# A change to a kernel

A Trainium2 kernel in raw Bass. Each change is traced through the code before it is run; then its result is given, and at the end why.

## The inputs

From the reference program:

~~~python
D_MODEL = 1024
BATCH = 1
SEQ = 256
DEPTH = 2
D_MIX = D_MODEL
N_MIXERS = 4
GROUP_W = D_MIX // N_MIXERS
MLA_HEADS = 4
MLA_V = GROUP_W // MLA_HEADS
MLA_NOPE = MLA_V
MLA_ROPE = MLA_NOPE // 2
MLA_Q_RANK = D_MODEL // 4
MLA_KV_RANK = D_MODEL // 8
ROPE_THETA = 10000.0
MAX_START = 4096
CONV_CH = GROUP_W
CONV_K = 3
GMLP_GROUPS = 4
GMLP_CHUNK = 128
NSA_HEADS = 4
NSA_DH = GROUP_W // NSA_HEADS
CMP_LEN = 32
CMP_STRIDE = 16
CMP_HIDDEN = 4 * NSA_DH
SEL_LEN = 64
N_SELECT = 16
WINDOW = 512
Q_BLOCK = 128
FORCE_SCORE = 1e4
D_FF = 7 * D_MODEL // 2
N_EXPERTS = 8
TOP_K = 2
EPS = 1e-6
NEG = -1e30
IN_SIZES = (MLA_Q_RANK, MLA_KV_RANK, MLA_ROPE,
            CONV_CH, CONV_CH, CONV_CH,
            GROUP_W, GROUP_W,
            NSA_HEADS * NSA_DH,
            NSA_DH, NSA_DH, NSA_DH, NSA_DH, NSA_DH, NSA_DH,
            NSA_HEADS * 3)
D_IN = sum(IN_SIZES)
kernel_name = 'hybrid_mla_conv_gmlp_nsa_moe'
~~~

The reference program's inputs, by name, type and shape:

~~~text
x: float32 [1, 256, 1024]
positions: int32 [1, 256]
attn_norm: float32 [2, 1024]
w_in: float32 [2, 1024, 2348]
mla_q_norm: float32 [2, 256]
mla_w_uq: float32 [2, 256, 384]
mla_kv_norm: float32 [2, 128]
mla_w_ukv: float32 [2, 128, 512]
conv_w: float32 [2, 3, 256]
gmlp_ln: float32 [2, 256]
gmlp_w_s: float32 [2, 4, 128, 128]
gmlp_b_s: float32 [2, 4, 128]
nsa_pe_k: float32 [2, 32, 64]
nsa_w1_k: float32 [2, 2048, 256]
nsa_w2_k: float32 [2, 256, 64]
nsa_pe_v: float32 [2, 32, 64]
nsa_w1_v: float32 [2, 2048, 256]
nsa_w2_v: float32 [2, 256, 64]
group_norm: float32 [2, 4, 256]
w_o: float32 [2, 1024, 1024]
ffn_norm: float32 [2, 1024]
dense_w_gate: float32 [1, 1024, 3584]
dense_w_up: float32 [1, 1024, 3584]
dense_w_down: float32 [1, 3584, 1024]
moe_router: float32 [1, 1024, 8]
moe_w_gate: float32 [1, 8, 1024, 3584]
moe_w_up: float32 [1, 8, 1024, 3584]
moe_w_down: float32 [1, 8, 3584, 1024]
final_norm: float32 [1024]
~~~

## The kernel

This version passes the check below. Parts that the changes do not touch are left out, as marked.

~~~python
from contextlib import ExitStack
import concourse.bass as bass
from concourse import mybir
ALU = mybir.AluOpType
ACT = mybir.ActivationFunctionType
F32 = mybir.dt.float32
F32R = mybir.dt.float32r
I32 = mybir.dt.int32
AX_X = mybir.AxisListType.X
P = 128
EPS = 1e-6
NEG = -1e30
TINY = 1.2e-38
NOPE, ROPE, HEADS = 64, 32, 4
QK = NOPE + ROPE
HALF = ROPE // 2
# ... lines 17 to 24 left out
W = 512
RING = 3
PARTS = 3
def hybrid_trunk(nc, x, positions, rope_inv, attn_norm, w_in, mla_q_norm, mla_w_uq, mla_kv_norm, mla_w_ukv,
# ... lines 29 to 31 left out
    _, SEQ, D = x.shape
    L = attn_norm.shape[0]
    NB = SEQ // P
    KT = D // P
# ... lines 36 to 38 left out
    E = moe_w_gate.shape[1]
# ... lines 40 to 49 left out
    NIN = len(IN_CHUNKS)
    MIX = NIN + 4
    assert MIX % RING == 0
    ORDER = [(0, 0, 0), (0, 0, 1), (1, 0, 0), (1, 0, 1)]
# ... lines 54 to 56 left out
    PIECES = len(ORDER)
# ... lines 58 to 63 left out
    SLOTS, FEW = P, P // 2
# ... lines 65 to 69 left out
    MAX_OVER = 2 * SEQ // (SLOTS + 1)
# ... lines 71 to 87 left out
    MOE_ORDER = []
# ... lines 89 to 93 left out
    NMOE = len(MOE_ORDER)
    EXTRA = NMOE - E * PIECES
    MOE_AT = {piece: j for j, piece in enumerate(MOE_ORDER)}
# ... lines 97 to 112 left out
        return sum((FEW if NARROW[i] else SLOTS) for i in range(a))
# ... lines 114 to 123 left out
    with ExitStack() as ctx:
        def sb(name, shape, dt=F32):
            return ctx.enter_context(nc.sbuf_tensor(name, shape, dt))
        def sem(name):
            return ctx.enter_context(nc.semaphore(name))
        bank = [ctx.enter_context(nc.psum_tensor(f"bank{i}", [P, W], F32)) for i in range(8)]
        with nc.sbuf_tensor("ring_l", [P, RING, KT * W], F32R) as ring_l:
            pass
        ring = sb("ring", [P, RING, KT * W])
        with nc.sbuf_tensor("more", [P, KT * W // 2], F32) as more:
            pass
        with nc.sbuf_tensor("more_l", [P, KT * W // 2], F32R) as more_l:
# ... lines 136 to 138 left out
        with nc.sbuf_tensor("most", [P, 2, KT * W // 2], F32) as most:
            pass
        with nc.sbuf_tensor("most_l", [P, 2, KT * W // 2], F32R) as most_l:
# ... lines 142 to 150 left out
        with nc.sbuf_tensor("wo_a", [P, 2, W], F32R) as wo_a:
            pass
        gel = tsb("gel", [P, NB, 2 * GW])
        with nc.sbuf_tensor("low_2", [P, 1, SEQ], F32R) as low_2:
            pass
        conv_u = tsb("conv_u", [P, NB, GW])
        with nc.sbuf_tensor("rt", [P, 4, NB, HEADS + 1, HALF], F32) as rt:
            pass
        conv_k = tsb("conv_k", [P, 3, NB, GW])
        with nc.sbuf_tensor("mask_r", [P, 3, P], F32R) as mask_r:
# ... lines 161 to 171 left out
        with nc.sbuf_tensor("low_01", [P, 2, SEQ], F32R) as low_01:
            pass
        nkT = tsb("nkT", [P, 2, SEQ])
        with nc.sbuf_tensor("wo_b", [P, 2, W], F32R) as wo_b:
# ... lines 176 to 179 left out
        with nc.sbuf_tensor("wo_f", [P, 2, W], F32R) as wo_f:
            pass
        prob = tsb("prob", [P, 2, W])
        with nc.sbuf_tensor("wo_e", [P, 2, W], F32R) as wo_e:
            pass
        probT = tsb("probT", [P, 2, W])
        with nc.sbuf_tensor("low_67", [P, 2, SEQ], F32R) as low_67:
# ... lines 187 to 195 left out
        with nc.sbuf_tensor("fetch", [P, 2 * NB, D], F32) as fetch:
            pass
        part_h = sb("part_h", [P, PARTS, KT * W // 2], F32R)
        with nc.sbuf_tensor("part_in", [P, PARTS, KT * W // 2], F32) as part_in:
            pass
        part_l = sb("part_l", [P, PARTS, KT * W // 2], F32R)
        xh = sb("xh", [P, KT, SEQ], F32R)
        xl = sb("xl", [P, KT, SEQ], F32R)
        with nc.sbuf_tensor("hTn", [P, 2 * W], F32) as hTn:
            pass
        with nc.sbuf_tensor("once_h", [P, 2, KT * W // 2], F32) as once_h:
            pass
        with nc.sbuf_tensor("once_hl", [P, 2, KT * W // 2], F32R) as once_hl:
            pass
# ... lines 210 to 212 left out
        xn = sb("xn", [P, KT, FEW])
# ... lines 214 to 219 stand in the diff
        q5 = xs_flat[:, 0:nq5].rearrange("p (b h d) -> p b h d", b=NB, h=HEADS + 1)
        kk = xs_flat[:, nq5:nq5 + nkk].rearrange("p (b h d) -> p b h d", b=NB, h=HEADS)
        with nc.sbuf_tensor("pxh", [P, KT, SEQ], F32R) as pxh:
            pass
        xT = sb("xT", [P, KT, SEQ])
        with nc.sbuf_tensor("once_y", [P, KT * W // 2], F32) as once_y:
            pass
        with nc.sbuf_tensor("once_yl", [P, KT * W // 2], F32R) as once_yl:
            pass
        y = sb("y", [P, NB, D])
        vv = y[:, :, 3 * GW:].rearrange("p b (h d) -> p b h d", h=HEADS)
        ws_raw = y[:, 0, :].rearrange("p (g j) -> p g j", g=L * 4)
# ... lines 232 to 250 stand in the diff
        ang = sb("ang", [P, NB, HALF])
# ... lines 252 to 262 stand in the diff
        vcd = sb("vcd", [P, HEADS * DH])
        sc = sb("sc", [P, NB * HEADS, 16])
# ... lines 265 to 270 stand in the diff
        gexp = sb("gexp", [P, NB, HEADS * 3])
# ... lines 272 to 274 left out
        rs = sb("rs", [P, 16])
# ... lines 276 to 278 left out
        above = sb("above", [P, NB, E])
        oh = sb("oh", [P, 2, NB, E])
        top = sb("top", [P, 2, NB])
# ... lines 282 to 287 stand in the diff
        rank_key = sb("rank_key", [P, E])
# ... lines 289 to 311 left out
        lgT = ggT[:, :, :].rearrange("p b t -> p (b t)")
# ... lines 313 to 315 left out
        kgate = sb("kgate", [P, 2, NB])
# ... lines 317 to 328 stand in the diff
        s_xh = sem("ffn_rows_high")
# ... lines 330 to 342 left out
        s_achain = sem("scalar_chain")
# ... lines 344 to 350 stand in the diff
        s_hb = sem("residual_block_ready")
        s_hms = sem("block_mean_square")
        s_hrs = sem("block_scale")
        s_yg = sem("gmlp_out")
        s_ym = sem("mla_out")
        s_xp = sem("rows_turned_in_psum")
# ... lines 357 to 399 left out
        s_oc = sem("compressed_out")
# ... lines 401 to 417 left out
        s_hid = sem("hidden_ready")
# ... lines 419 to 431 stand in the diff
        s_xep = sem("expert_rows_in_psum")
# ... lines 433 to 452 left out
        m_ye = sem("moe_out_ready")
# ... lines 454 to 460 stand in the diff
        def columns(name, i):
            c = row_at[name] + i
            return cols[:, c:c + 1]
# ... lines 464 to 469 left out
        def piece_ready(eng, f, j):
            r = j % (2 * RING)
            if isinstance(f, int):
                eng.wait_ge(landed[r], f * (16 * DENSE_ROUNDS) + 16 * (j // (2 * RING) + 1))
                return
            slot = RING_SLOTS[r]
            moe_loads = (NMOE - EXTRA_PIECES - slot + MOE_SLOTS - 1) // MOE_SLOTS
            eng.wait_ge(landed[r], (f - (E + 1)) * (16 * DENSE_ROUNDS)
                        + 16 * (DENSE_ROUNDS + moe_loads + j // (2 * RING) + 1))
        def used_before(f):
            return f * PIECES if isinstance(f, int) else f * PIECES + EXTRA
        def splits_before(g, n):
            return n if isinstance(g, int) else g * PIECES + (MORE_SPLITS + n)
        def past(eng, signal, value):
            if not (isinstance(value, int) and value <= 0):
                eng.wait_ge(signal, value)
# ... lines 486 to 502 stand in the diff
            PLACE.append(("once", ONCE_AT.index(j)) if j in ONCE_AT else
                         ("slot", j - sum(a < j for a in ONCE_AT)))
        FIRST_IN = {i: j for j, (kind, i) in enumerate(PLACE) if kind == "slot"}
        def moe_place(j):
            return PLACE[j] if j < len(PLACE) else ("slot", (j - EXTRA_PIECES) % MOE_SLOTS)
        def moe_in(j):
            kind, i = moe_place(j)
            return MOE_IN[i] if kind == "slot" else ONCE_IN[i]
# ... lines 511 to 516 left out
        RING_SLOTS = list(range(RING_AT, RING_AT + 2)) + list(range(REST_AT, REST_AT + 2 * RING - 2))
        def moe_landed(eng, j):
            kind, slot = moe_place(j)
# ... lines 520 to 524 left out
            eng.wait_ge(MOE_LANDED[slot], 16 * (rounds + load + 1))
# ... lines 526 to 551 left out
        def quarter_in_psum(eng, m, part, half):
            if half < halves(m) - 1:
                eng.wait_ge(m_qp, 2 * (turns_before(m) - m) + part * (halves(m) - 1) + half + 1)
            else:
                eng.wait_ge(s_used, PIECES + last_piece(part, m) + 1)
# ... lines 557 to 563 left out
        for e, m in GATHER_STEP.items():
            if e == 1:
                GATHER_AT[MOE_AT[1, m, 4]] = (e, 0)
            elif NARROW[e]:
                GATHER_AT[last_piece(1, m)] = (e, 0)
            else:
                GATHER_AT[MOE_AT[1, m, 1]], GATHER_AT[MOE_AT[1, m, 3]] = (e, 0), (e, 1)
        SLOTS_AT = {MOE_AT[1, 0, 0]: 1}
# ... lines 572 to 577 stand in the diff
        ROWS_KNOWN_AT = MOE_AT[1, 9, 2]
        assert not STEP_NARROW[GATES_STEP - 1] and GATES_STEP not in GATHER_STEP.values()
# ... lines 580 to 586 left out
        def gather_bank(e, r):
            return bank[6 + r if e == 0 else 7 if e == 1 else 6]
# ... lines 589 to 635 left out
        XB = KT // 2
# ... lines 637 to 639 left out
        def _(sp):
            def reader(q):
                l, j = divmod(q, MIX)
                if j < NIN:
                    return s_inl, MIX_SPLITS * l + 2 * (j + 1)
                if j < NIN + 2:
                    return s_hp, 2 * l + j - NIN + 1
                return s_wo, 7 * l + 4 + (j - NIN - 2)
            def load(q, dst, src):
                l, j = divmod(q, MIX)
                if j >= RING:
                    sp.wait_ge(*reader(q - RING))
                elif l:
                    sp.wait_ge(s_hi, PIECES - 2 * RING + 2 * (j + 1))
                    sp.wait_ge(s_lo, PIECES - 2 * RING + 2 * (j + 1))
                sp.dma_start(dst, src).then_inc(loaded[q % RING], 16)
            def tiled(q):
                return wtile[q % RING].rearrange("p (k n) -> p k n", k=KT)
            def load_mixer(l):
                q = chunk_mix[l]
                for j, (c, n) in enumerate(IN_CHUNKS):
                    if l == 0 and j == 1:
                        sp.wait_ge(s_rows, 16 * len(row_loads))
                    if l == 0 and j == RING:
                        for dst, src in small_loads:
                            sp.dma_start(dst, src).then_inc(s_small, 16)
                    src = w_in[l, :, c:c + n].rearrange("(k p) n -> p k n", p=P)
                    if q == 0:
                        sp.dma_start(half_chunk(0, 0, n), src[:, 0:KT // 2, :]).then_inc(s_first, 16)
                        sp.dma_start(half_chunk(0, 1, n), src[:, KT // 2:, :]).then_inc(loaded[0], 16)
# ... lines 670 to 679 left out
            def load_ffn(f, l, wg, wu, wd, g=0):
                for j, (part, n, hh) in enumerate(ORDER):
                    if j < 2 * RING:
                        sp.wait_ge(*reader(MIX * (l + 1) - RING + j // 2))
                    if j < 2 * RING and not isinstance(f, int):
                        sp.wait_ge(s_used, used_before(f))
                    past(sp, s_hi, splits_before(g, j - 2 * RING + 1))
                    past(sp, s_lo, splits_before(g, j - 2 * RING + 1))
                    if part < 2:
                        src = (wg, wu)[part][hh * D // 2:(hh + 1) * D // 2, n * W:(n + 1) * W]
# ... lines 690 to 693 left out
                    sp.dma_start(piece_in[j % (2 * RING)].rearrange("p (k n) -> p k n", k=k),
                                 src.rearrange("(k p) n -> p k n", p=P)).then_inc(landed[j % (2 * RING)], 16)
            def load_experts():
                expert = [0] * E
                for j, (part, m, i) in enumerate(MOE_ORDER):
# ... lines 699 to 705 stand in the diff
                        sp.wait_ge(s_used, PIECES + moe_before(j) + 1)
# ... lines 707 to 712 stand in the diff
                        sp.wait_ge(s_yg, L)
                    elif slot == 2:
                        sp.wait_ge(s_qp, NB * L)
                    elif slot == RING_AT:
                        sp.wait_ge(*reader(MIX * L - RING))
                    elif slot == RING_AT + 2:
# ... lines 719 to 725 stand in the diff
                        sp.wait_ge(s_lp, 1)
                    w = (moe_w_gate, moe_w_up, moe_w_down)[part]
                    w = w[0, bass.ds(expert[a], 1), :, :].rearrange("o k n -> (o k) n") if a else w[0, 0]
                    if part < 2:
                        k, wide = 1, n
                        src = w[i * P:(i + 1) * P, c:c + n]
# ... lines 732 to 737 stand in the diff
                load_ffn(f, L - 1, *(w[0, bass.ds(e, 1), :, :].rearrange("o k n -> (o k) n")
                                     for w in (moe_w_gate, moe_w_up, moe_w_down)), g)
            for b in range(NB):
                sp.dma_start(h[:, b, :], x[0, b * P:(b + 1) * P, :]).then_inc(s_x[b], 16)
            sp.wait_ge(s_zero, 1)
            for dst, src in row_loads[1::2]:
                sp.dma_start(dst, src).then_inc(s_rows, 16)
            load_mixer(0)
            load_ffn(0, 0, dense_w_gate[0], dense_w_up[0], dense_w_down[0])
            load_mixer(1)
# ... lines 748 to 753 stand in the diff
                    load_moe(e, i + (E + 1), i + (E + 1 - NARROWS))
            for i, (b, c, n) in enumerate(OUT_PARTS):
                sp.wait_ge(s_y, 2 * L + i + 1)
                sp.dma_start(out[0, b * P:(b + 1) * P, c:c + n], xs[:, b, c:c + n]).then_inc(s_out, 16)
            sp.wait_ge(s_out, 16 * len(OUT_PARTS))
        @block.gpsimd
        def _(pool):
            pc_n = [0]
            def link(ins):
                pc_n[0] += 1
                ins.then_inc(s_pchain, 1)
                pool.wait_ge(s_pchain, pc_n[0])
# ... lines 766 to 796 left out
            pool.tensor_copy(iota_s[:, :], iota_i[:, :]).then_inc(s_const, 1)
            def root(src, dst, n, signal):
                link(pool.tensor_scalar(src, src, EPS, None, ALU.add))
                pool.tensor_tensor(dst, src, neghalf[:, 0:n], ALU.pow).then_inc(signal, 1)
            for l in range(L):
# ... lines 802 to 812 left out
                for i, (g, n) in enumerate(((1, 2 * NB), (0, NB), (3, NB))):
                    c = 8 + NB * g
                    pool.wait_ge(s_gms, 3 * l + i + 1)
                    root(ms[:, c:c + n], rs[:, c:c + n], n, s_gsc)
                for b in range(NB):
                    pool.wait_ge(s_hms, NB * l + b + 1)
                    root(ms[:, b:b + 1], rs[:, b:b + 1], 1, s_hrs)
            for e in range(E - 1):
                pool.wait_ge(m_ye, e + 1)
                if NARROW[e]:
                    for side in range(2):
                        pool.dma_start(parked[rows_before(e):rows_before(e + 1), side * W:(side + 1) * W],
                                       ye[side * FEW:(side + 1) * FEW, 0:W]).then_inc(m_park, 16)
# ... lines 826 to 832 stand in the diff
                                        in_offset=bass.IndirectOffsetOnAxis(ap=krow[:, k, b:b + 1], axis=0)
                                        ).then_inc(m_fetch[n], 16)
            pool.wait_ge(s_h, 2 * L)
            root(ms[:, 0:NB], rs[:, 0:NB], NB, s_rs)
        @block.tensor
        def _(pe):
            def mm(o, lhsT, rhs, start, stop):
                return nc.tensor.matmul(o, lhsT, rhs, start=start, stop=stop)
            def turn(o, src, n=P):
                return nc.tensor.transpose(o, src, ident[0:n, 0:n])
            def turn_residual(b, half, banks):
                for k in range(KT // 2 * half, KT // 2 * (half + 1)):
                    i = turn(bank[banks[k // 2]][:, (k % 2) * SEQ + b * P:(k % 2) * SEQ + (b + 1) * P],
                             h[:, b, k * P:(k + 1) * P])
                    if k % 2 and b == NB - 1:
                        i.then_inc(s_xp, 1)
# ... lines 849 to 898 left out
            def project(l):
                for j, (c, n) in enumerate(IN_CHUNKS):
# ... lines 901 to 904 left out
                    for hh in range(2):
# ... lines 906 to 918 left out
                        for b in range(NB):
# ... lines 920 to 923 left out
                            for k in range(0 if p else 2, KT // 2):
                                kk_ = KT // 2 * hh + k
# ... lines 926 to 1021 left out
            def compressed_values(l):
# ... lines 1023 to 1025 left out
                i.then_inc(s_oc, 1)
# ... lines 1027 to 1103 left out
            def turn_group(l, g):
# ... lines 1105 to 1115 left out
                i.then_inc(s_xp, 1)
# ... lines 1117 to 1139 left out
            def ffn(f, blocks, c=0, g=0):
# ... lines 1141 to 1146 left out
                def piece(j):
# ... lines 1148 to 1179 left out
                    last.then_inc(s_used, 1)
                for j in range(PIECES - 2):
# ... lines 1182 to 1185 left out
                    if blocks == 2 and j == PIECES - 4:
                        turn_hidden(FS - 1)
                if blocks != 2:
                    turn_hidden(FS - 1)
                piece(PIECES - 2)
# ... lines 1191 to 1196 stand in the diff
                                  gm[:, b, :], b == 0, b == NB - 1)
                last.then_inc(s_xep, 1)
# ... lines 1199 to 1215 left out
                    ffn(0, 2)
# ... lines 1217 to 1223 stand in the diff
                pe.wait_ge(s_xTv if i % 2 else s_xTa, t + 2 * (i // 2 + 1))
                for k in (2 * i, 2 * i + 1):
                    c = 32 * (k % 4)
                    last = mm(bank[0][c:c + 32, 0:SEQ], w_r4[:, k, :], xT[:, k, :],
                              k < 4, k >= 4)
                if i == 1:
# ... lines 1230 to 1245 stand in the diff
                pe.wait_ge(s_ye, m + 1)
                for b in range(NB):
                    for half in range(2):
                        last = mm(bank[6 - 2 * b + half][:, :], ggT[:, b, :], ye[:, half * W:(half + 1) * W],
                                  True, True)
# ... lines 1251 to 1264 stand in the diff
                m = GATHER_STEP[e]
                if r == 0:
# ... lines 1267 to 1269 left out
                elif r == 1:
                    pe.wait_ge(m_xl, rounds_before(e, low=True) + 1)
                elif NARROW[e]:
                    pe.wait_ge(m_xl, rounds_before(e, low=True))
                else:
                    pe.wait_ge(m_hTl, turns_before(m, low=True))
# ... lines 1276 to 1289 stand in the diff
                pe.wait_ge(m_gm, NB + E - 1)
# ... lines 1291 to 1294 left out
            def scatter_last(r):
                half, b = divmod(r, 2)
                rows = slice(half * FEW, (half + 1) * FEW)
# ... lines 1298 to 1300 left out
                mm(bank[(6, 7, 4, 5)[r]][:, :], ggT[rows, b, :], ye[rows, 0:W], True, True).then_inc(m_ysp, 1)
# ... lines 1302 to 1323 left out
            def narrow_piece(j):
                part, m, i = MOE_ORDER[j]
                (e, chunk), n = STEPS[m], STEP_CHUNK[m][1]
                wide = n // 2
# ... lines 1328 to 1341 left out
                else:
# ... lines 1343 to 1347 left out
                    for k in range(2):
                        for side in range(2):
                            kk_, at_ = 2 * i + k, k * D + side * W
# ... lines 1351 to 1354 left out
                last.then_inc(s_used, 1)
            def moe_piece(j):
# ... lines 1357 to 1363 left out
                pe.wait_ge(s_lo, PIECES + WIDE_N[j] + 1)
# ... lines 1365 to 1378 left out
                else:
# ... lines 1380 to 1383 left out
                    for side in range(2):
                        for k in range(2):
                            kk_, at_ = 2 * i + k, k * D + side * W
# ... lines 1387 to 1390 left out
                last.then_inc(s_used, 1)
# ... lines 1392 to 1403 left out
            pe.wait_ge(s_over, 1)
            n_over = pe.value_load(over_i[0:1, 0:1], min_val=0, max_val=MAX_OVER)
# ... lines 1406 to 1415 left out
        def _(act):
# ... lines 1417 to 1419 left out
            def copy(dst, src, scale=1.0):
                return nc.scalar.activation(dst, src, ACT.Copy, scale=scale)
# ... lines 1422 to 1435 left out
            def turned(t):
                for k in (0, 4):
                    act.wait_ge(s_xp, XB * t + k // 2 + 1)
                    copy(xT[:, k:k + 2, :].rearrange("p k t -> p (k t)"),
                         bank[FFN_BANK[k // 2]][:, :]).then_inc(s_xTa, 2)
            def split(f, j):
                piece_ready(act, f, j)
                past(act, s_used, used_before(f) + (j - PARTS + 1))
                copy(part_h[:, j % PARTS, :], piece_in[j % (2 * RING)]).then_inc(s_hi, 1)
            def split_moe(j):
                n = WIDE_N[j]
                moe_landed(act, j)
                act.wait_ge(s_used, PIECES + (WIDE_J[n - PARTS] if n >= PARTS else n - PARTS) + 1)
                own = piece_width(j)
                copy(part_h[:, n % PARTS, 0:own], moe_in(j)[:, 0:own]).then_inc(s_hi, 1)
            def in_high(l, p):
# ... lines 1452 to 1461 left out
                elif l and not hh:
                    act.wait_ge(s_used, PIECES)
# ... lines 1464 to 1476 left out
            def group_out(l, g):
                act.wait_ge(s_xp, XB * (3 * l + 1) + TURN_PLACE[g] + 1)
# ... lines 1479 to 1487 left out
            copy(cols[:, :], bank[7][:, 0:P]).then_inc(s_cols, 1)
            act.wait_ge(s_cols, 1)
            for l in range(L):
                if l:
                    first_high(l)
                for k in range(KT):
                    if k % 2 == 0:
                        act.wait_ge(s_xp, XB * 3 * l + k // 2 + 1)
# ... lines 1496 to 1508 left out
                for j, (c, n) in enumerate(IN_CHUNKS):
# ... lines 1510 to 1514 left out
                    copy(proj[:, 0, c:c + n], bank[4 + (NB * j) % 4][:, 0:n], rs[:, 0:1]).then_inc(s_pea, 1)
# ... lines 1516 to 1524 left out
                    if j == NIN - 3:
# ... lines 1526 to 1528 left out
                        copy(cT[:, 2, :], bank[3][:, 0:SEQ], columns("kv", l)).then_inc(s_cT, 1)
# ... lines 1530 to 1627 left out
                def block_squares(b):
                    act.wait_ge(s_hb, 4 * l + 2 * b + 2)
                    square(h[:, b, :], D ** -0.5, ms[:, b:b + 1])
                    squares_done(s_hms)
                if l:
# ... lines 1633 to 1643 stand in the diff
                            act.wait_ge(s_xp, XB * 2 + k // 2 + 1)
                        copy(xh[:, k, :], bank[FFN_BANK[k // 2]][:, (k % 2) * SEQ:(k % 2 + 1) * SEQ],
# ... lines 1646 to 1648 left out
                    def ffn(f, blocks, c=0):
                        def silu(n):
                            act.wait_ge(s_used, used_before(f) + (AT[0, n, 1] + 1))
                            past(act, s_hid, c * FS + n)
                            if blocks == 2:
                                act.wait_ge(s_hrs, NB)
# ... lines 1655 to 1668 left out
            def rows_from(m):
                act.wait_ge(s_used, m * PIECES + ((E + 2) * PIECES + EXTRA))
# ... lines 1671 to 1681 left out
            def rows_high(e, r):
# ... lines 1683 to 1689 left out
                for k in range(KT // 2):
                    kk_ = KT // 2 * r + k
# ... lines 1692 to 1708 left out
            def moe_out(e):
                act.wait_ge(s_used, PIECES + last_piece(2, END_OF[e]) + 1)
# ... lines 1711 to 1743 left out
            act.wait_ge(s_over, 1)
            n_over = act.value_load(over_i[0:1, 0:1], min_val=0, max_val=MAX_OVER)
# ... lines 1746 to 1759 left out
        def _(dve):
            ch = [0]
            def link(ins):
                ch[0] += 1
                ins.then_inc(s_chain, 1)
                dve.wait_ge(s_chain, ch[0])
            def tt(o, a, b, op):
                return nc.vector.tensor_tensor(o, a, b, op)
            def ts(o, a, s1, s2, op0, op1=None):
                if op1 is None:
                    return nc.vector.tensor_scalar(o, a, s1, None, op0)
                return nc.vector.tensor_scalar(o, a, s1, s2, op0, op1)
# ... lines 1772 to 1782 left out
            def split_moe(j):
                n = WIDE_N[j]
                dve.wait_ge(s_hi, PIECES + n + 1)
                own = piece_width(j)
                tt(moe_low(j)[:, 0:own], moe_in(j)[:, 0:own],
                   part_h[:, n % PARTS, 0:own].bitcast(F32), ALU.subtract).then_inc(s_lo, 1)
# ... lines 1789 to 1804 left out
            def group_out(l, g, b):
                dve.wait_ge(s_xp, XB * (3 * l + 1) + TURN_PLACE[g] + 1)
# ... lines 1807 to 1816 left out
            def output_low(l, pairs):
                for j, g in pairs:
                    slot = (chunk_mix[l] + NIN + 2 + j) % RING
# ... lines 1820 to 1822 left out
            def turned(t):
                for k in (2, 6):
                    dve.wait_ge(s_xp, XB * t + k // 2 + 1)
                    nc.vector.tensor_copy(xT[:, k:k + 2, :].rearrange("p k t -> p (k t)"),
                                          bank[FFN_BANK[k // 2]][:, :]).then_inc(s_xTv, 2)
            for l in range(L):
# ... lines 1829 to 1842 left out
                for j, (c, n) in enumerate(IN_CHUNKS):
# ... lines 1844 to 1852 left out
                    if j == 1:
                        dve.wait_ge(s_crs, l + 1)
                        for b in range(NB):
                            ts(cn[:, b, 0:QR], proj[:, b, CQ:CQ + QR], rs[:, 2 + b:3 + b], None, ALU.mult)
                            i = ts(cn[:, b, QR:], proj[:, b, CKV:CKV + KVR], rs[:, 4 + b:5 + b], None, ALU.mult)
                        i.then_inc(s_cn, 1)
                    if j == NIN - 3:
                        dve.wait_ge(s_pea, NIN * l + j + 1)
                        dve.wait_ge(s_pev, NIN * l + j + 1)
                        if l == 0:
                            dve.wait_ge(s_small, SMALL)
                            c_ = row_at["ffn"] + KT * (L - 1)
# ... lines 1865 to 1871 stand in the diff
                            i = tt(conv_k[:, k, :, :], conv_u[:, :, :], w, ALU.mult)
                        i.then_inc(s_cu, 1)
                        if l == 0:
                            link(nc.vector.tensor_copy(pos_f[:, :], pos_i[:, :]))
                            for b in range(NB):
                                link(ts(ang[:, b, :], inv[:, :], pos_f[:, b:b + 1], None, ALU.mult))
                            link(ts(turns[:, :, :], ang[:, :, :], 0.15915494309189535, ROUND_MAGIC, ALU.mult, ALU.add))
                            link(ts(turns[:, :, :], turns[:, :, :], -ROUND_MAGIC, None, ALU.add))
                            for part in (TWO_PI_HI, TWO_PI_LO):
                                link(ts(sin_t[:, :, :], turns[:, :, :], part, None, ALU.mult))
# ... lines 1882 to 1886 left out
                            ts(ang[:, :, :], ang[:, :, :], PI_SAFE, -PI_SAFE, ALU.min, ALU.max).then_inc(s_ang, 1)
# ... lines 1888 to 1948 left out
                for n in range(NU):
# ... lines 1950 to 1976 left out
                    if n == 5:
# ... lines 1978 to 1984 left out
                        dve.wait_ge(s_xp, XB * (3 * l + 1))
# ... lines 1986 to 2028 left out
                dve.wait_ge(s_oc, l + 1)
# ... lines 2030 to 2058 left out
                else:
# ... lines 2060 to 2067 left out
                    def ffn(f, blocks, c=0, g=0):
                        def product(n):
                            dve.wait_ge(s_sg, c * FS + (n + 1))
                            dve.wait_ge(s_used, used_before(f) + (AT[1, n, 1] + 1))
# ... lines 2072 to 2090 left out
                    for b in range(NB):
                        for half in range(2):
                            if b and half:
                                dve.wait_ge(s_used, PIECES)
# ... lines 2095 to 2098 left out
                    dve.wait_ge(s_hd, 2 * NB)
                    dve.sem_inc(s_h, 1)
# ... lines 2101 to 2107 stand in the diff
            dve.wait_ge(s_lp, 2)
            link(nc.vector.tensor_copy(lg[:, :, :].rearrange("p b e -> p (b e)"), bank[1][:, 0:NB * E]))
# ... lines 2110 to 2112 left out
            link(i)
            for b in range(NB):
# ... lines 2115 to 2121 stand in the diff
                link(i)
                for k in range(2):
# ... lines 2124 to 2126 left out
                dve.wait_ge(s_hrs, NB * L)
                tt(gd[:, 0, :], gd[:, 0, :], rs[:, 0:NB], ALU.mult).then_inc(s_lm, 1)
# ... lines 2129 to 2136 left out
            def first_slots():
                dve.wait_ge(s_rk, 1)
# ... lines 2139 to 2142 left out
            def slots(n, key, done, sides):
                n = n - 1
                ts(eqm[:, :], key, cnt[:, 0:1], None, ALU.is_equal).then_inc(s_col, 1)
# ... lines 2146 to 2148 left out
                ts(cnt[:, 0:1], cnt[:, 0:1], 1.0, None, ALU.add).then_inc(s_col, 1)
# ... lines 2150 to 2179 left out
            def moe_rows_low(e, r):
                dve.wait_ge(m_xe, rounds_before(e) + r + 1)
                side = WIDE_AT.index(e) % 2
                for k in range(KT // 2):
                    kk_, cs = KT // 2 * r + k, slice(side * P, (side + 1) * P)
# ... lines 2185 to 2199 left out
            def token_rows():
# ... lines 2201 to 2206 left out
                link(tt(kval[:, :, :], row_base[:, None, :].to_broadcast(wide), rsg[:, 0], ALU.add))
                for k in range(2):
                    tt(ksel[:, k], oh[:, k], keep[:, :, :], ALU.mult)
                link(ts(rt_a[:, :, :], oh[:, 0], 0.0, None, ALU.is_gt))
                for k in range(2):
                    if k:
                        link(ts(rt_a[:, :, :], oh[:, 1], 0.0, None, ALU.is_gt))
                    link(nc.vector.tensor_reduce(kgate[:, k, :], ksel[:, k], AX_X, ALU.add))
# ... lines 2215 to 2224 stand in the diff
            def add_last(r):
                dve.wait_ge(m_ysp, r + 1)
# ... lines 2227 to 2229 left out
            def expert_order():
                square = [P, E, E]
                dve.wait_ge(s_rk, 2)
# ... lines 2233 to 2246 left out
                nc.vector.tensor_copy(order_i[:, :], order_f[:, :]).then_inc(s_sel, 1)
# ... lines 2248 to 2254 left out
            def crowded():
# ... lines 2256 to 2266 left out
                nc.vector.tensor_copy(over_i[:, :], over_f[:, :]).then_inc(s_over, 1)
# ... lines 2268 to 2294 left out
            dve.wait_ge(s_over, 1)
            n_over = dve.value_load(over_i[0:1, 0:1], min_val=0, max_val=MAX_OVER)
# ... lines 2297 to 2310 left out
            for b, c, n in OUT_PARTS:
                nc.vector.scalar_tensor_tensor(out=xs[:, b, c:c + n], in0=h[:, b, c:c + n], scalar=rs[:, b:b + 1],
                                               in1=fin_row[:, c:c + n], op0=ALU.mult, op1=ALU.mult).then_inc(s_y, 1)
# ... lines 2314 to 2334 left out
~~~

## The check

Each version is built for the chip and then run in the instruction-level simulator with its race detector on. The run must end, and the outputs must be finite and agree with the reference within bounds. A version can fail by a data race, a semaphore race, a deadlock, NaN or inf, wrong values, a read of memory that it has not written, or a refusal by the build. The simulator fills memory that was never written with NaN and refuses most reads of bytes that still belong to an earlier tile.

## Change 1, to the kernel above

~~~diff
--- before.py
+++ after.py
@@ -214,6 +214,10 @@
         h = sb("h", [P, NB, D])
         with nc.sbuf_tensor("first", [P, 2, 2 * W], F32R) as first:
             pass
+        with nc.sbuf_tensor("scaled", [P, KT * W // 2], F32) as scaled:
+            pass
+        with nc.sbuf_tensor("scaled_l", [P, KT * W // 2], F32R) as scaled_l:
+            pass
         xs = sb("xs", [P, NB, D])
         xs_flat = xs[:, :, :].rearrange("p b n -> p (b n)")
         nq5, nkk = NB * (HEADS + 1) * QK, NB * HEADS * QK
@@ -232,19 +236,17 @@
         with nc.sbuf_tensor("spare_l", [P, KT * W // 2], F32R) as spare_l:
             pass
         spare = sb("spare", [P, KT * W // 2])
+        with nc.sbuf_tensor("late_l", [P, KT * W // 2], F32R) as late_l:
+            pass
+        with nc.sbuf_tensor("late", [P, KT * W // 2], F32) as late:
+            pass
         vrows = sb("vrows", [P, P])
-        cols = sb("cols", [P, P])
-        ident = sb("ident", [P, P])
         amask = sb("amask", [P, P])
-        tri = sb("tri", [P, P])
-        ones = sb("ones", [P, P])
         shift = sb("shift", [P, 2, P])
         carry = sb("carry", [P, 2, P])
         iota_i = sb("iota_i", [P, P], I32)
-        iota_s = sb("iota_s", [P, P])
         cmask = sb("cmask", [P, NB, 16])
         cvalid = sb("cvalid", [P, NB])
-        neghalf = sb("neghalf", [P, 16])
         pos_i = sb("pos_i", [P, NB], I32)
         pos_f = sb("pos_f", [P, NB])
         inv = sb("inv", [P, HALF])
@@ -252,11 +254,6 @@
         turns = sb("turns", [P, NB, HALF])
         sin_t = sb("sin_t", [P, NB, HALF])
         cos_t = sb("cos_t", [P, NB, HALF])
-        fin_row = sb("fin_row", [P, D])
-        w_r = sb("w_r", [P, KT, E])
-        bn = sb("bn", [P, NB, 6])
-        mv = sb("mv", [P, NB, 2])
-        fold = sb("fold", [P, 16])
         hidT = sb("hidT", [P, CH // P, 16])
         hidR = sb("hidR", [P, CH // P, HEADS, 32])
         kcT = sb("kcT", [P, 16])
@@ -265,6 +262,17 @@
         scm = sb("scm", [P, NB * HEADS])
         pc = sb("pc", [P, NB, HEADS, 32])
         pcs = sb("pcs", [P, NB * HEADS])
+        w_r = sb("w_r", [P, KT, E])
+        cols = sb("cols", [P, P])
+        ident = sb("ident", [P, P])
+        tri = sb("tri", [P, P])
+        ones = sb("ones", [P, P])
+        iota_s = sb("iota_s", [P, P])
+        neghalf = sb("neghalf", [P, 16])
+        fin_row = sb("fin_row", [P, D])
+        bn = sb("bn", [P, NB, 6])
+        mv = sb("mv", [P, NB, 2])
+        fold = sb("fold", [P, 16])
         nmax = sb("nmax", [P, 2, HEADS])
         psums = sb("psums", [P, 3, NB * HEADS])
         prec = sb("prec", [P, 3, NB * HEADS])
@@ -282,6 +290,7 @@
         gw = sb("gw", [P, 2, NB])
         gd = sb("gd", [P, 3, NB])
         rsg = sb("rsg", [P, 3, NB, E])
+        chosen = sb("chosen", [P, NB, E])
         cnt = sb("cnt", [P, 2])
         total = sb("total", [P, E])
         okey = sb("okey", [P, 2, E])
@@ -317,12 +326,13 @@
         krow_f = sb("krow_f", [P, 2, NB])
         krow = sb("krow", [P, 2, NB], mybir.dt.uint32)
         parked = nc.dram_tensor("parked", [rows_before(E - 1), D], F32).ap()
+        kept = nc.dram_tensor("kept", [NB * P, D], F32).ap().rearrange("(b p) n -> p b n", p=P)
         fetched = [fetch[:, n, :] for n in range(2 * NB)]
         hid = y[:, 1, :].rearrange("p (s n) -> p s n", s=2)
         ye = y[:, 0, :]
         loaded = [sem(f"ring_loaded{i}") for i in range(RING)]
         landed = [sem(f"piece_landed{i}") for i in range(2 * RING)]
-        landed_more = [sem(f"piece_landed_more{i}") for i in range(5 + PARTS)]
+        landed_more = [sem(f"piece_landed_more{i}") for i in range(7 + PARTS)]
         s_hi = sem("high_part_ready")
         s_lo = sem("low_part_ready")
         s_used = sem("piece_used")
@@ -344,7 +354,7 @@
         s_pchain = sem("pool_chain")
         s_ms = sem("mean_square_ready")
         s_rs = sem("rms_scale_ready")
-        s_xs = sem("rows_scaled")
+        s_keep = sem("residual_rows_kept")
         s_gms = sem("group_mean_squares")
         s_gsc = sem("group_scales")
         s_gxs = sem("groups_scaled")
@@ -419,13 +429,11 @@
         s_hT = sem("hidden_turned")
         s_hTh = sem("hidden_turned_high")
         s_hTl = sem("hidden_turned_low")
-        s_wr = sem("router_weights_scaled")
         s_lp = sem("logits_in_psum")
-        s_lt = sem("logit_parts_ready")
         s_lm = sem("logit_gap_ready")
         s_le = sem("logit_gap_exp")
-        s_sel = sem("selection_ready")
-        s_over = sem("crowded_experts_known")
+        s_sel = sem("router_weights_logit_parts_selection_order_ready")
+        s_over = sem("crowded_experts_then_token_rows_known")
         s_rk = sem("ranks_in_psum")
         s_gm = sem("slot_matrices_ready")
         s_col = sem("expert_columns")
@@ -454,7 +462,6 @@
         m_ysp = sem("moe_scattered")
         m_add = sem("moe_added")
         m_park = sem("moe_out_parked")
-        m_row = sem("token_rows_known")
         m_fetch = [sem(f"token_rows_fetched{n}") for n in range(2 * NB)]
         m_comb = sem("token_rows_added")
         m_once = sem("once_pieces_landed")
@@ -486,17 +493,17 @@
         wtile = [ring[:, s, :] for s in range(RING)]
         piece_in = [ring[:, j // 2, (j % 2) * (KT * W // 2):(j % 2 + 1) * (KT * W // 2)] for j in range(2 * RING)]
         piece_low = [ring_l[:, j // 2, (j % 2) * (KT * W // 2):(j % 2 + 1) * (KT * W // 2)] for j in range(2 * RING)]
-        MOE_IN = ([spare[:, :], more[:, :], most[:, 0, :]] + piece_in[0:2] + [most[:, 1, :]] +
-                  [part_in[:, i, :] for i in range(PARTS)] + piece_in[2:] + [xT[:, :, :].rearrange("p k t -> p (k t)")])
-        MOE_LOW = ([spare_l[:, :], more_l[:, :], most_l[:, 0, :]] + piece_low[0:2] + [most_l[:, 1, :]] +
-                   [part_l[:, i, :] for i in range(PARTS)] + piece_low[2:] + [pxh[:, :, :].rearrange("p k t -> p (k t)")])
-        MOE_LANDED = (landed_more[0:3] + landed[0:2] + landed_more[3:4 + PARTS] + landed[2:] + landed_more[4 + PARTS:])
+        MOE_IN = ([spare[:, :], more[:, :], most[:, 0, :]] + piece_in[0:2] + [most[:, 1, :], late[:, :]] +
+                  [part_in[:, i, :] for i in range(PARTS)] + [scaled[:, :]] + piece_in[2:] + [xT[:, :, :].rearrange("p k t -> p (k t)")])
+        MOE_LOW = ([spare_l[:, :], more_l[:, :], most_l[:, 0, :]] + piece_low[0:2] + [most_l[:, 1, :], late_l[:, :]] +
+                   [part_l[:, i, :] for i in range(PARTS)] + [scaled_l[:, :]] + piece_low[2:] + [pxh[:, :, :].rearrange("p k t -> p (k t)")])
+        MOE_LANDED = (landed_more[0:3] + landed[0:2] + landed_more[3:6 + PARTS] + landed[2:] + landed_more[6 + PARTS:])
         MOE_SLOTS = len(MOE_IN)
         RING_AT = 3
-        REST_AT = RING_AT + 3 + PARTS
+        REST_AT = RING_AT + 5 + PARTS
         ONCE_IN = [once_y[:, :], once_h[:, 0, :], once_h[:, 1, :]]
         ONCE_LOW = [once_yl[:, :], once_hl[:, 0, :], once_hl[:, 1, :]]
-        ONCE_AT = [RING_AT + 4, MOE_SLOTS, MOE_SLOTS + 2]
+        ONCE_AT = [RING_AT + 4, MOE_SLOTS - 2, MOE_SLOTS]
         EXTRA_PIECES = len(ONCE_AT)
         PLACE = []
         for j in range(MOE_SLOTS + EXTRA_PIECES):
@@ -572,6 +579,7 @@
         for e, m in GATHER_STEP.items():
             if e > 1:
                 SLOTS_AT[MOE_AT[1, m, 3] if NARROW[e] else MOE_AT[0, m, 1]] = e
+        KEEP_AT = MOE_AT[1, 1, 0]
         GATES_STEP = STEP_OF[E - 1, 0]
         GATES_AT = MOE_AT[1, GATES_STEP, 0]
         GATE_SHARES_AT = MOE_AT[1, 5, 2]
@@ -699,7 +707,7 @@
                     a, (c, n) = STEPS[m][0], STEP_CHUNK[m]
                     if a and (part, m, i) == (0, STEP_OF[a, 0], 0):
                         if a == 1:
-                            sp.wait_ge(s_sel, 2)
+                            sp.wait_ge(s_sel, 4)
                         expert[a] = sp.value_load(order_i[0:1, a:a + 1], min_val=0, max_val=E - 1)
                     kind, slot = moe_place(j)
                     if j >= len(PLACE):
@@ -707,6 +715,8 @@
                     elif kind == "once":
                         if slot == 0:
                             sp.wait_ge(s_gxs, 3 * L)
+                        elif slot == 1:
+                            sp.wait_ge(*reader(MIX * L - 1))
                         elif slot == 2:
                             sp.wait_ge(s_hms, NB * L)
                     elif slot == 1:
@@ -719,7 +729,11 @@
                         sp.wait_ge(s_sv, L)
                         sp.wait_ge(s_kcp, L)
                     elif slot == RING_AT + 3:
+                        sp.wait_ge(s_oc, L)
+                    elif slot == RING_AT + 4:
                         sp.wait_ge(s_y, 2 * L - 1)
+                    elif slot == REST_AT - 1:
+                        sp.wait_ge(s_xp, XB * (3 * (L - 1) + 1) + 4)
                     elif slot in RING_SLOTS:
                         sp.wait_ge(*reader(MIX * L - RING + RING_SLOTS.index(slot) // 2))
                     elif slot == MOE_SLOTS - 1:
@@ -732,6 +746,8 @@
                     else:
                         k, wide = 2, D
                         src = w[c + i * k * P:c + (i + 1) * k * P, :]
+                    if j == KEEP_AT:
+                        sp.dma_start(kept, h[:, :, :]).then_inc(s_keep, 16)
                     sp.dma_start(moe_in(j)[:, 0:k * wide].rearrange("p (k n) -> p k n", k=k),
                                  src.rearrange("(p k) n -> p k n", p=P)).then_inc(MOE_LANDED[slot] if kind == "slot" else m_once, 16)
             def load_moe(e, f, g):
@@ -748,6 +764,10 @@
             load_experts()
             sp.wait_ge(s_over, 1)
             n_over = sp.value_load(over_i[0:1, 0:1], min_val=0, max_val=MAX_OVER)
+            with sp.If(n_over > 0):
+                sp.wait_ge(s_used, PIECES + NMOE)
+                sp.wait_ge(s_keep, 16)
+                sp.dma_start(xs[:, :, :], kept).then_inc(s_keep, 16)
             with sp.Fori(0, MAX_OVER) as i:
                 with sp.If(n_over > i):
                     e = sp.value_load(over_i[0:1, bass.ds(i + 1, 1)], min_val=0, max_val=E - 1)
@@ -826,7 +846,7 @@
                 else:
                     pool.dma_start(parked[rows_before(e):rows_before(e + 1), :], ye).then_inc(m_park, 16)
             pool.wait_ge(m_park, 16 * parks_before(E - 1))
-            pool.wait_ge(m_row, 1)
+            pool.wait_ge(s_over, 2)
             for n in range(2 * NB):
                 k, b = divmod(n, 2)
                 pool.indirect_dma_start(out=fetched[n], out_offset=None, in_=parked,
@@ -1191,6 +1211,7 @@
                 piece(PIECES - 1)
             def gather(n):
                 pe.wait_ge(s_gm, n + 1)
+                pe.wait_ge(s_keep, 32)
                 for k in range(KT):
                     for b in range(NB):
                         last = mm(bank[6 + k // 4][:, (k % 4) * P:(k % 4 + 1) * P], xs[:, b, k * P:(k + 1) * P],
@@ -1217,7 +1238,7 @@
             def warm(count):
                 for _ in range(count):
                     mm(bank[7][:, :], part_h[:, 0, 0:P], part_h[:, 0, 0:W], True, True)
-            pe.wait_ge(s_wr, 1)
+            pe.wait_ge(s_sel, 1)
             pe.wait_ge(s_hi, PIECES + 1)
             t = 4 * (3 * (L - 1) + 2)
             for i in range(KT // 2):
@@ -1230,16 +1251,16 @@
                     warm(1)
             last.then_inc(s_lp, 1)
             warm(3)
-            pe.wait_ge(s_lt, 1)
+            pe.wait_ge(s_sel, 2)
             for b in range(NB):
                 last = mm(bank[1][:, b * E:(b + 1) * E], lgT[:, b * P:(b + 1) * P], fold[:, 0:E], True, True)
             last.then_inc(s_lp, 1)
             warm(6)
-            pe.wait_ge(s_sel, 1)
-            mm(bank[2][:, 0:2 * E], tri[:, :], rsg[:, 1].rearrange("p b e -> p (b e)"), True, False)
-            mm(bank[2][:, E:2 * E], ones[:, :], rsg[:, 1, 0, :], False, True).then_inc(s_rk, 1)
+            pe.wait_ge(s_sel, 3)
+            mm(bank[2][:, 0:2 * E], tri[:, :], chosen[:, :, :].rearrange("p b e -> p (b e)"), True, False)
+            mm(bank[2][:, E:2 * E], ones[:, :], chosen[:, 0, :], False, True).then_inc(s_rk, 1)
             for b in range(NB):
-                last = mm(bank[0][:, 0:E], ones[:, :], rsg[:, 1, b, :], b == 0, b == NB - 1)
+                last = mm(bank[0][:, 0:E], ones[:, :], chosen[:, b, :], b == 0, b == NB - 1)
             last.then_inc(s_rk, 1)
             warm(1)
             def scatter(m):
@@ -1251,14 +1272,12 @@
                 last.then_inc(s_ysp, 1)
             def gather_expert(e, r):
                 if e == 0:
-                    if r == 0:
-                        pe.wait_ge(s_xs, 1)
                     for k in range(KT // 2):
                         for b in range(NB):
                             if r == 0 and k == 0:
                                 pe.wait_ge(m_gm, b + 1)
                             kk_ = KT // 2 * r + k
-                            last = mm(gather_bank(e, r)[:, k * P:(k + 1) * P], xs[:, b, kk_ * P:(kk_ + 1) * P],
+                            last = mm(gather_bank(e, r)[:, k * P:(k + 1) * P], h[:, b, kk_ * P:(kk_ + 1) * P],
                                       gm[:, b, :], b == 0, b == NB - 1)
                     last.then_inc(m_xep, 1)
                     return
@@ -1276,14 +1295,14 @@
                 if NARROW[e]:
                     for k in range(KT):
                         for b in range(NB):
-                            last = mm(gather_bank(e, 0)[:, k * FEW:(k + 1) * FEW], xs[:, b, k * P:(k + 1) * P],
+                            last = mm(gather_bank(e, 0)[:, k * FEW:(k + 1) * FEW], h[:, b, k * P:(k + 1) * P],
                                       gm[:, b, 0:FEW], b == 0, b == NB - 1)
                     last.then_inc(m_xep, 1)
                     return
                 for k in range(KT // 2):
                     for b in range(NB):
                         kk_ = KT // 2 * r + k
-                        last = mm(gather_bank(e, r)[:, k * P:(k + 1) * P], xs[:, b, kk_ * P:(kk_ + 1) * P],
+                        last = mm(gather_bank(e, r)[:, k * P:(k + 1) * P], h[:, b, kk_ * P:(kk_ + 1) * P],
                                   gm[:, b, :], b == 0, b == NB - 1)
                 last.then_inc(m_xep, 1)
             def turn_gates_last():
@@ -1633,11 +1652,6 @@
                     block_squares(0)
                     turned(3 * l + 2)
                     block_squares(1)
-                    act.wait_ge(s_xp, XB * (3 * l + 2))
-                    for b in range(NB):
-                        act.wait_ge(s_hrs, NB * l + b + 1)
-                        i = copy(xs[:, b, :], h[:, b, :], rs[:, b:b + 1])
-                    i.then_inc(s_xs, 1)
                 else:
                     for k in range(KT):
                         if k % 2 == 0:
@@ -1865,7 +1879,7 @@
                             for r in range(32 // E):
                                 i = tt(w_r4[:, :, r * E:(r + 1) * E], w_r[:, :, :],
                                        cols[:, c_:c_ + KT, None].to_broadcast([P, KT, E]), ALU.mult)
-                            i.then_inc(s_wr, 1)
+                            i.then_inc(s_sel, 1)
                         link(tt(conv_u[:, :, :], proj[:, :, CC:CC + GW], proj[:, :, CHV:CHV + GW], ALU.mult))
                         for k in range(3):
                             w = cw_row[:, l:l + 1, k * GW:(k + 1) * GW].to_broadcast([P, NB, GW])
@@ -2101,7 +2115,7 @@
                     dve.wait_ge(s_h, 2)
             dve.wait_ge(s_lp, 1)
             wide = [P, NB, E]
-            nc.vector.tensor_copy(lgT, bank[0][:, 0:SEQ]).then_inc(s_lt, 1)
+            nc.vector.tensor_copy(lgT, bank[0][:, 0:SEQ]).then_inc(s_sel, 1)
             link(tt(rank_hot[:, :, :], iota_s[:, None, 0:E].to_broadcast([P, E, E]),
                     iota_s[:, 0:E, None].to_broadcast([P, E, E]), ALU.is_ge))
             link(ts(rank_hot[:, :, :], rank_hot[:, :, :], TINY, None, ALU.mult))
@@ -2115,7 +2129,10 @@
                 i = tt(beats[:, b], margin[:, b], rank_hot[:, :, :], ALU.is_ge)
             link(i)
             link(nc.vector.tensor_reduce(above[:, :, :], beats, AX_X, ALU.add))
-            ts(rsg[:, 1], above[:, :, :], 2.0, None, ALU.is_lt).then_inc(s_sel, 1)
+            ts(chosen[:, :, :], above[:, :, :], 2.0, None, ALU.is_lt).then_inc(s_sel, 1)
+            dve.wait_ge(s_sel, 3)
+            dve.wait_ge(s_hrs, NB * L)
+            link(tt(rsg[:, 1], chosen[:, :, :], rs[:, 0:NB, None].to_broadcast(wide), ALU.mult))
             def gates():
                 for k in range(2):
                     i = ts(oh[:, k], above[:, :, :], float(k), None, ALU.is_equal)
@@ -2215,10 +2232,12 @@
                     link(tt(ksel[:, k], rt_a[:, :, :], keep[:, :, :], ALU.mult))
                     link(tt(ksel[:, k], ksel[:, k], kval[:, :, :], ALU.mult))
                     link(nc.vector.tensor_reduce(krow_f[:, k, :], ksel[:, k], AX_X, ALU.add))
-                nc.vector.tensor_copy(krow[:, :, :], krow_f[:, :, :]).then_inc(m_row, 1)
+                nc.vector.tensor_copy(krow[:, :, :], krow_f[:, :, :]).then_inc(s_over, 1)
             def add_fetched(n):
                 k, b = divmod(n, 2)
                 dve.wait_ge(m_fetch[n], 16)
+                if n == 0:
+                    dve.wait_ge(s_keep, 16)
                 past(dve, m_comb, n - 1)
                 nc.vector.scalar_tensor_tensor(out=h[:, b, :], in0=fetched[n], scalar=kgate[:, k, b:b + 1],
                                                in1=h[:, b, :], op0=ALU.mult, op1=ALU.add).then_inc(m_comb, 1)
~~~

### Trace

1. Hunks in order.
- Overlays `scaled`/`scaled_l` are placed on `xs`, and `late_l`/`late` on the small tensors from `vrows`. `cols`, `ident`, `tri`, `ones`, `iota_s`, `neghalf`, `fin_row`, `w_r`, `bn`, `mv`, `fold` move behind `pcs`.
- New: `chosen`, DRAM `kept`, ten `landed_more`, `s_keep`. Gone: `s_xs`, `s_wr`, `s_lt`, `m_row`.
- `MOE_IN`, `MOE_LOW`, `MOE_LANDED`, `REST_AT`, `ONCE_AT` change; `KEEP_AT` is new.
- SP: `s_sel` 4, waits for once slot 1, slot 6, slot 7 and slot `REST_AT - 1`, the store of `h`, and the conditional reload of `xs`.
- Pool: `s_over` 2. PE: `s_keep` 32, `s_sel` 1/2/3, ranks from `chosen`, gathers from `h`.
- ACT: scaling into `xs` removed. DVE: `s_sel` increments, `rsg[:, 1] = chosen * rs`, `s_over` in `token_rows`, `s_keep` 16 in `add_fetched`.

2. Slot tables. `MOE_IN` has 3+2+1+1+3+1+4+1 = 16 entries. `MOE_LANDED` has 3+2+6+4+1 = 16. Slot 5 is `most[1]`, 6 `late`, 7-9 `part_in`, 10 `scaled`, 11-14 ring pieces, 15 `xT`. `REST_AT` = 3+5+3 = 11, so `RING_SLOTS` = 3, 4, 11..14. `MOE_LOW` has the same order. The indices agree.

3. Place order. `ONCE_AT` = [7, 14, 16]. Pieces 0..6 take slots 0..6, 8..13 take slots 7..12, 15 takes 13, 17 takes 14, 18 takes 15. Does once slot 1 at j=14 lose cover? Earlier, ring index 5 sat at j=13 and its wait was `reader(MIX * L - 1)`. Now j=13 is ring index 3. The added `sp.wait_ge(*reader(MIX * L - 1))` restores exactly that wait. Once slot 2 keeps `s_hms` at 4.

4. `scaled` on `xs`. Both are 8192 bytes per partition. The last layer's rows in `xs` must be finished when the DMA for slot 10 starts. Its wait is `XB * (3 * (L - 1) + 1) + 4` = 4*4+4 = 20. The residual turn of layer 1 takes `s_xp` to 16 and the four groups to 20. The removed ACT block waited for `XB * (3 * l + 2)` = 20 before overwriting `xs`, the same value. The DMA is therefore no earlier than the old overwrite.

5. End of `xs`. The final `xs[:, b, c:c + n]` writes follow `add_last`, which waits on `m_ysp`, incremented by PE after the expert pieces. For a piece that is split, PE waits for `s_lo` before reading it, and DVE waits for `s_hi` before the subtract that raises `s_lo`, so the ACT read of `scaled` and the DVE write of `scaled_l` are also behind it.

6. `late` extent, in bytes: `vrows` 512, `amask` 1024, `shift` 2048, `carry` 3072, `iota_i` 3584, `cmask` 3712, `cvalid`, `pos_i`, `pos_f` 3736, `inv` 3800, `ang`, `turns`, `sin_t`, `cos_t` 4312, `hidT` 4440, `hidR` 5464, `kcT` 5528, `vcd` 6552, `sc` 7064, `scm` 7096, `pc` 8120, `pcs` 8152. The 8192-byte piece thus reaches 40 bytes into `w_r`, or with 32-byte padding only into `pcs`. `w_r` is last read when `w_r4` is built under `if l == 0`. `cols`, `ident`, `tri`, `ones` are beyond it.

7. Does `sp.wait_ge(s_oc, L)` release all of those? `s_oc` comes from the last matmul of `compressed_values`, fed by `vcd` and probabilities made from `sc`, `pc`. Rope tables, conv shifts and row loads belong to earlier stages, and SP has already waited for `s_qp`, `s_sv` and `s_kcp`. The last readers of `amask` and `cvalid` lie in omitted lines; this point stays open, with no printed reader after `s_oc`.

8. The store to `kept`. `KEEP_AT = MOE_AT[1, 1, 0]` comes behind the sixteen gate and up pieces of step 0 and at least one of step 1, if steps run in order (`MOE_ORDER` is left out), so j is at least 17. At j=16 SP waited for `s_hms` 4. ACT squares both blocks after `s_hb` 8, so `h` is complete. The next printed change of `h` is `add_fetched(0)`, which waits for `s_keep` 16; the Trainium skill's page "DMA: Bandwidth & Descriptors" says only the full 16 means everything landed. Closed.

9. The reload. SP waits for `s_used` at `PIECES + NMOE`, then `s_keep` 16, then issues `xs` from `kept`. PE's overflow gather waits for 32, which only both DMAs reach, in sequence. With `n_over` 0 neither the reload nor the gather runs, so 32 is not awaited. No cycle: PE reaches all expert pieces before the loop.

10. PE reads `h` in the gathers without `s_xs`. PE already turned `h` for `s_xp` 24, and `m_gm` puts it behind DVE. The gathers for expert 7 belong to earlier steps than its first; `m_fetch` comes after parks of experts 0..6, whose `m_ye` stands on later `s_used` values. "TensorE: Matmul & The Clock Gate" states that matmuls complete in program order, so those reads are done before `h` changes.

11. Scaling. Previously `xs = h * rs` with a 0/1 `gm`. Now `rsg[:, 1]` holds `chosen * rs`. DVE waits for `s_hrs` at NB*L = 4 before it, and links it. Ranks and totals use `chosen`, still 0/1. Could the factor also enter the scatter or `keep`? `rsg` has separate planes for rank, selection and gate; the `slots` lines are omitted. Nothing printed multiplies the gate plane by plane 1. `rs[:, 0:NB]` is rewritten only after `s_h` 2L.

12. `s_sel`. Increment 1 is `w_r4` in layer 0. Increment 2 is behind `s_lp` 1, which PE gives after seeing 1. Increment 3 is behind `s_lp` 2, after PE saw 2. Increment 4 is behind `s_rk` 2, after PE saw 3. Each awaited value has one source.

13. `s_over`. Increment 1 is meant for `crowded`, 2 for `token_rows`, both on DVE; the call sites are omitted, though `ROWS_KNOWN_AT` is as late as step 9 and the semaphore's name gives that order. DVE is strict FIFO per the Trainium skill's "TensorE: Matmul & The Clock Gate", and links stand between. Waits for 1 stay true at 2, and only Pool waits for 2.

14. Removed ACT block: the waits `s_xp` 20 and `s_hrs` go with it. ACT has just passed `turned(3 * l + 2)`, beyond 20, and the only printed use needing `s_hrs` now is DVE's, which waits itself.

15. Forecast. No printed line gives a fault that is met on every schedule. The riskiest new access is the DMA into `late`, closed as far as printed by `sp.wait_ge(s_oc, L)`, with omitted readers of `cvalid` and `amask` as the residual risk; next is the omitted use of `rsg[:, 1]`. The expectation is a pass.

Verdict before the run: it passes the check (chance of passing: 75 in 100).

### Result

The version passed the check. It also gave the right result on a Trainium2 chip.

## Why change 1 passed

A near version failed with a data race:

~~~text
RaceCondition: Single-core race (core 0)
WRITE(once_h) without proper synchronization with prior op READ(low_67) which is PE instruction #2276, but this WRITE is only synchronized with PE instructions through #2273. The current op is SDMA packets on HWDGE queue of SP (qSPDynamicHW) engines 0,1,2,3,4,5,6,7,8,9,10,11,12,13,14,15 (#99 on engine 0).
Prior Instruction I-4983 :  PE Matmult out=[dt.float32@bank2_set:[[512, 128], [1, 512]]] in=[dt.float32r@wo_b_set:[[1024, 128], [1, 512]], dt.float32r@low_67_set+128:[[512, 128], [1, 128]]] start_tensor_calc=False stop_tensor_calc=False tile_size=(128, 128) tile_position=(0, 0) 
[cut]
~~~

From that version to this one:

~~~diff
--- before.py
+++ after.py
@@ -716,4 +716,6 @@
                         if slot == 0:
                             sp.wait_ge(s_gxs, 3 * L)
+                        elif slot == 1:
+                            sp.wait_ge(*reader(MIX * L - 1))
                         elif slot == 2:
                             sp.wait_ge(s_hms, NB * L)
~~~

The weak point is the piece at j = 14, placed as once slot 1 in `once_h[:, 0, :]`. With `MOE_SLOTS` = 16 and `ONCE_AT` = [7, 14, 16], piece 13 takes slot 12, which is ring index 3, so its wait is `reader(MIX * L - 2)`: `s_wo` at 11. Before the change slot 12 was ring index 5, and the wait ahead of j = 14 was `reader(MIX * L - 1)`: `s_wo` at 12. Adding `late` and `scaled` moved that last ring wait behind j = 14.

The new branch `elif slot == 1:` with `sp.wait_ge(*reader(MIX * L - 1))` puts it back. The near version differs only by lacking it. Its message shows a write of `once_h` on SP's queue against PE's read of `low_67` in an output matmul using `wo_b`, ordered with PE only through #2273 while the read is #2276. That the write is the j = 14 piece is likely; the message names `once_h`, not the half.

The deciding rule comes from code and message: a DMA into a shared buffer must wait for the last PE reader of the bytes, and an earlier reader's count does not cover it. The overlay addresses are left out, so the overlap is known from the message.

The trace in hindsight. The forecast was right. Step 3 decided it and names the wait that the near run lacks.

False steps:
- Step 1, "ten `landed_more`" as new: the list grows from 8 to 10, so two are new.
- Step 4, "no earlier than the old overwrite": the DMA needs `s_xp` 20, but the old ACT copy followed `turned(3 * l + 2)`, which waits for 23, and `s_hrs`.
- Step 6, "only into `pcs`": with 32-byte padding `pc` ends at 8192, so `pcs` is not reached.
- Step 8, "squares both blocks after `s_hb` 8": `block_squares(0)` waits for 6 and only `block_squares(1)` for 8. `s_hms` at 4 still stands behind both.
- Step 14, "the only printed use needing `s_hrs` now is DVE's": ACT's `silu` also waits, with `act.wait_ge(s_hrs, NB)` in the dense layer. It has its own wait, so nothing is lost.

Steps 7, 8, 10, 11 and 13 rest partly on left-out lines. The pass settles, for the simulator, the doubts on `amask`, `cvalid` and plane 1 of `rsg`. Step 15 ranked `late` as riskiest; the near run shows `once_h` as a place that broke.

To carry over. When slots are added to a load sequence whose waits also cover later loads on the same queue, recount which wait stands before each reused buffer, above all for entries with no wait of their own.
